# A change to a kernel

A Trainium2 kernel in Tile. Each change is traced through the code before it is run; then its result is given, and at the end why.

## The inputs

From the reference program:

~~~python
D_MODEL = 1024
BATCH = 1
SEQ = 512
DEPTH = 1
D_MIX = D_MODEL
D_SSM = D_MIX // 2
D_FNO = D_MIX - D_SSM
SSM_GROUP = 16
N_SSM_GROUPS = D_SSM // SSM_GROUP
SSM_STATE = 64
N_FOURIER_GROUPS = 4
FOURIER_GROUP = D_FNO // N_FOURIER_GROUPS
DT_MIN = 1e-3
DT_MAX = 1e-1
PEER_HEADS = 8
PEER_NKEYS = 128
PEER_EXPERTS = PEER_NKEYS * PEER_NKEYS
PEER_TOPK = 16
PEER_QDIM = 256
PEER_HALF = PEER_QDIM // 2
PEER_BLOCK = 128
RMS_EPS = 1e-6
kernel_name = "hybrid_s5_fnet_peer_encoder_block"
~~~

The reference program's inputs, by name, type and shape:

~~~text
x: float32 [1, 512, 1024]
norm1_g: float32 [1, 1024]
w_in: float32 [1, 1024, 1024]
ssm_a_re: float32 [1, 2, 32, 64]
ssm_a_im: float32 [1, 2, 32, 64]
ssm_log_step: float32 [1, 2, 32]
ssm_b_re: float32 [1, 2, 32, 64, 16]
ssm_b_im: float32 [1, 2, 32, 64, 16]
ssm_c_re: float32 [1, 2, 32, 16, 64]
ssm_c_im: float32 [1, 2, 32, 16, 64]
ssm_d: float32 [1, 32, 16]
w_glu: float32 [1, 512, 512]
w_fourier: float32 [1, 4, 128, 128]
w_out: float32 [1, 1024, 1024]
norm2_g: float32 [1, 1024]
w_query: float32 [1, 1024, 2048]
sub_keys: float32 [1, 8, 2, 128, 128]
expert_u: float32 [1, 16384, 1024]
expert_v: float32 [1, 16384, 1024]
final_g: float32 [1024]
~~~

## The kernel

This version passes the check below. Parts that the changes do not touch are left out, as marked.

~~~python
import math
from contextlib import ExitStack
import numpy as np
import concourse.bass as bass
import concourse.tile as tile
from concourse import mybir
from concourse.masks import make_identity
FT = mybir.dt.float32
FR = mybir.dt.float32r
I32 = mybir.dt.int32
U32 = mybir.dt.uint32
AF = mybir.ActivationFunctionType
OP = mybir.AluOpType
AX = mybir.AxisListType
S, D = 512, 1024
NT = S // 128
KD = D // 128
NGRP, PST, CG = 32, 64, 16
TC = 8
NCH = S // TC
HEADS, TOPK = 8, 16
# ... lines 22 to 25 left out
TD = NDENSE * 128
JA = 90
IG = 8
# ... lines 29 to 47 left out
POSITIONS = [[n for n, (a, b) in enumerate(CANDS) if (a + 1) * (b + 1) <= r1] for _, r1 in RANKS]
C1 = 6.28125
C2 = float(np.float32(2 * math.pi - C1))
C3 = float(np.float32(2 * math.pi - C1 - float(np.float32(2 * math.pi - C1))))
PI_LO = 3.1415925
def bc(ap, shape):
    return ap.to_broadcast(shape)
def build(ctx, tc, A, dbg=None, stop=None):
    nc = tc.nc
    ve, se, ge, te = nc.vector, nc.scalar, nc.gpsimd, nc.tensor
    consts = ctx.enter_context(tc.tile_pool(name="consts", bufs=1))
    keep = ctx.enter_context(tc.tile_pool(name="keep", bufs=1))
    blk = ctx.enter_context(tc.tile_pool(name="blk", bufs=2))
# ... lines 61 to 63 left out
    dram = ctx.enter_context(tc.tile_pool(name="dram", bufs=1, space=bass.MemoryType.DRAM))
# ... lines 65 to 68 left out
    def acc_stage(bufs, fixed=None):
        accs.close()
        acc_pool[:] = accs.enter_context(tc.tile_pool(name="pacc", bufs=bufs, space=bass.MemoryType.PSUM)), bufs
        if fixed:
            return accs.enter_context(tc.tile_pool(name=fixed, bufs=1, space=bass.MemoryType.PSUM)).tile([128, 512], FT, name=fixed)
    def mm_bank():
        return bank("mm", 2)
    def misc_bank():
        return bank("misc", 2)
    def mm3(ps, ah, al, bh, bl, first, last):
        te.matmul(ps, lhsT=ah, rhs=bh, start=first, stop=False)
        te.matmul(ps, lhsT=ah, rhs=bl, start=False, stop=False)
        te.matmul(ps, lhsT=al, rhs=bh, start=False, stop=last)
    pace = [None]
    def split(raw, shape, hi, lo, eng=None):
        se.activation(hi, raw, AF.Copy)
        ins = (eng or ve).tensor_tensor(lo, raw, hi.bitcast(FT), OP.subtract)
# ... lines 86 to 89 left out
    ident = consts.tile([128, 128], FT, name="ident")
    make_identity(nc, ident)
    eps = consts.tile([128, 1], FT, name="eps")
    ve.memset(eps, EPS)
    ssd = consts.tile([128, 4], FT, name="ssd")
    nc.sync.dma_start(ssd, A["ssm_d"])
    xv = A["x"].rearrange("(k j) d -> j k d", j=TC)
    ov = A["out"].rearrange("(k j) d -> j k d", j=TC)
    def load_x(pool):
        x = [pool.tile([128, D], FT, name=f"x{i}") for i in range(NT)]
# ... lines 100 to 103 left out
    def rstd_of(ss):
        r = keep.tile([128, 1], FT, tag="rstd", bufs=4, name="rstd")
        se.activation(r, ss, AF.Sqrt, bias=eps, scale=1.0 / D)
        ve.reciprocal(r, r)
        return r
    def sumsq(xt, scr):
        ss = keep.tile([128, 1], FT, tag="ss", bufs=4, name="ss")
        se.activation(scr, xt, AF.Square, accum_out=ss)
        return ss
    def row(pool, name, tag=None, bufs=1):
        t = pool.tile([128, D], FT, name=name, tag=tag or name, bufs=bufs)
        nc.sync.dma_start(t, bass.AP(tensor=A[name].tensor, offset=A[name].offset, ap=[[0, 128], [1, D]]))
        return t
    def normed(xt, out, g, scr=None):
        r = rstd_of(sumsq(xt, out if scr is None else scr))
        ve.scalar_tensor_tensor(out, xt, r, g, op0=OP.mult, op1=OP.mult)
    def turned_parts(t, hi, lo, i, bank=misc_bank):
        cs = slice(i * 128, (i + 1) * 128)
        pss = []
        for k in range(0, KD, 4):
            ps = bank()
            for a in range(4):
                te.transpose(ps[:, a * 128:(a + 1) * 128], t[:, (k + a) * 128:(k + a + 1) * 128], ident)
            pss.append(ps[:, :].rearrange("p (k t) -> p k t", k=4))
        for k, src in zip(range(0, KD, 4), pss):
            se.activation(hi[:, k:k + 4, cs], src, AF.Copy)
            ve.tensor_tensor(lo[:, k:k + 4, cs], src, hi[:, k:k + 4, cs].bitcast(FT), OP.subtract)
    left = ExitStack()
    ygp = left.enter_context(tc.tile_pool(name="ygp", bufs=1))
    fpl = left.enter_context(tc.tile_pool(name="fT", bufs=1))
    s5 = ExitStack()
    sc = s5.enter_context(tc.tile_pool(name="s5c", bufs=1, side="right"))
    sw = s5.enter_context(tc.tile_pool(name="s5w", bufs=1, side="right"))
    pro = ExitStack()
    sp = pro.enter_context(tc.tile_pool(name="pro", bufs=1))
    ctx.enter_context(tc.manual_schedule())
    hs_ = ExitStack()
    hp = hs_.enter_context(tc.tile_pool(name="hT", bufs=1, side="right"))
    hTh = hp.tile([128, KD, S], FR, name="hTh")
    hTl = hp.tile([128, KD, S], FR, name="hTl")
    zpair = [ygp.tile([128, 2, S], FT, tag=f"z{q}", name=f"zc{q}") for q in range(2)]
    zc = [zpair[q // 2][:, q % 2] for q in range(4)]
    yg = zc
    zd = dram.tile([4, TC, 128, NCH], FT, name="zd")
    yd = dram.tile([4, 128, 8, NCH], FT, name="yd")
    kd = dram.tile([8, CG, 4, (2 * TC - 1) * CG], FT, name="kd")
    def load(pool, name, shape, src=None, queue=None):
        t = pool.tile(shape, FT, name=name)
        (queue or nc.sync).dma_start(t, A[name] if src is None else src)
        return t
    def w_raw(c):
        raw = blk.tile([128, 1024], FT, tag="raw", bufs=3, name="raw")
        nc.sync.dma_start(raw.rearrange("p (k c) -> p k c", k=KD),
                          A["w_in"][:, c * 128:(c + 1) * 128].rearrange("(k p) c -> p k c", p=128))
        return raw
    def w_parts(raw, eng=None):
        h, l = (blk.tile([128, 1024], FR, tag=t, bufs=3, name=t) for t in ("whi", "wlo"))
        split(raw, None, h, l, eng)
        return [t.rearrange("p (k c) -> p k c", k=KD) for t in (h, l)]
    def zT(ps, w, ts=slice(0, S)):
        h, l = w
        for k in range(KD):
            mm3(ps[:, ts], h[:, k], l[:, k], hTh[:, k, ts], hTl[:, k, ts], k == 0, k == KD - 1)
# ... lines 167 to 185 stand in the diff
    lam = load(sp, "ssm_lam", [128, 3, G])
    are, aim, lst = (lam[:, c] for c in range(3))
    def load_tile(i):
        xt = sw.tile([128, D], FT, tag="v", bufs=3, name="xt") if i < 3 else sw.tile([128, D], FT, tag="win", name="xt")
        for h in range(2):
            nc.sync.dma_start(xt[h * 64:(h + 1) * 64], xv[2 * i + h])
        return xt
    xt = [load_tile(0)]
    g1 = row(sw, "norm1_g", tag="winT", bufs=2)
    xt.append(load_tile(1))
    raws = [w_raw(0)]
    xt.append(load_tile(2))
    raws.append(w_raw(1))
    xt.append(load_tile(3))
# ... lines 200 to 207 stand in the diff
    ve.tensor_tensor(dre, are, step, OP.mult)
    r1 = sp.tile([128, G], FT, name="r1")
# ... lines 210 to 216 stand in the diff
    for m in range(6):
        ve.tensor_scalar(ang[:, 1 + m], ang[:, 0], float(TC * 2 ** m), None, op0=OP.mult)
    rnd = sp.tile([128, NA, G], FT, name="rnd")
    ve.tensor_scalar(rnd, ang, 1.0 / (2 * math.pi), MAGIC, op0=OP.mult, op1=OP.add)
    ve.tensor_scalar(rnd, rnd, MAGIC, None, op0=OP.subtract)
    for c in (C1, C2, C3):
        ve.scalar_tensor_tensor(ang, rnd, -c, ang, op0=OP.mult, op1=OP.add)
    ve.tensor_scalar(ang, ang, PI_LO, -PI_LO, op0=OP.min, op1=OP.max)
    csn = sp.tile([128, 2, NA, G], FT, name="csn")
# ... lines 226 to 254 stand in the diff
    ve.tensor_tensor(pw[:, 0, 1], r1, csn[:, 0, 0], OP.mult)
    ve.tensor_tensor(pw[:, 1, 1], r1, csn[:, 1, 0], OP.mult)
# ... lines 257 to 289 stand in the diff
    ve.tensor_tensor(den[:, 0], den[:, 0], den[:, 1], OP.add)
    ve.reciprocal(den[:, 0], den[:, 0])
# ... lines 292 to 298 stand in the diff
    def z_fourier(g, w, ks):
        if ks.start == 0:
            zf[g] = acc_bank()
        ps = zf[g]
        h, l = w
        for k in ks:
            mm3(ps, h[:, k], l[:, k], hTh[:, k], hTl[:, k], k == 0, k == KD - 1)
        if ks.stop == KD:
            h = fpl.tile([128, S], FR, tag=f"fTh{g}", name="fTh")
            l = fpl.tile([128, S], FR, tag=f"fTl{g}", name="fTl")
            se.activation(h, ps, AF.Copy)
# ... lines 310 to 359 stand in the diff
            se.activation(kb0[:, a2:a2 + 2], pv2[32:48, :, TC * CG:(TC + 1) * CG], AF.Copy)
        ve.tensor_tensor(kf[0:16, :, 0:CG], kf[0:16, :, 0:CG], kb0, OP.add)
        nc.sync.dma_start(kd[n, :, :, 0:(TC - 1) * CG], kf[32:48, :, CG:TC * CG])
        nc.sync.dma_start(kd[n, :, :, (TC - 1) * CG:], kf[0:16, :, 0:TC * CG])
    def toeplitz(n):
        toep = sw.tile([128, GQ, TC * CG], FT, name="toep", bufs=2)
        for g in range(GQ):
            src = kd[n, :, g]
            nc.sync.dma_start(toep[:, g], bass.AP(tensor=src.tensor, offset=src.offset,
# ... lines 369 to 420 stand in the diff
    ends = {}
    def states_load(n, pool=sw, tag="yT"):
        if n % 2:
            yT = ends[n] = pool.tile([128, S], FT, tag=tag, name="yT")
            nc.sync.dma_start(yT.rearrange("r (i k) -> r i k", i=TC), yd[n // 2].rearrange("(i c) g k -> (c g) i k", i=TC))
    def states_end(n):
        if n % 2:
            q, yT = n // 2, ends.pop(n)
            ve.scalar_tensor_tensor(yT, zc[q], ssd[:, q:q + 1], yT, op0=OP.mult, op1=OP.add)
# ... lines 430 to 441 stand in the diff
        fstate["a"] = ash, asl
    traw = {}
    def table_load(i):
        traw[i] = raw = blk.tile([128, 2, 512], FT, tag="raw", bufs=3, name="raw")
        nc.sync.dma_start(raw, A["dft_t"][:, i * 128:(i + 1) * 128].rearrange("c p t -> p c t"))
    def table(i, c):
        h = fp.tile([128, 512], FR, tag=f"tbh{c}", name="tbh")
        l = fp.tile([128, 512], FR, tag=f"tbl{c}", name="tbl")
        split(traw[i][:, c], None, h, l, ge)
        fstate["tab", c] = h, l
    def columns(i):
        ash, asl = fstate["a"]
        pqh = fp.tile([128, 4, 2, 128], FR, tag="pqh", name="pqh")
        pql = fp.tile([128, 4, 2, 128], FR, tag="pql", name="pql")
        for a2 in range(2):
            ps = mm_bank()
            for a in range(2):
                g = 2 * a2 + a
                cs = slice(i * 128, (i + 1) * 128)
                mm3(ps[:, a * 256:(a + 1) * 256], fT[g][0][:, cs], fT[g][1][:, cs],
                    ash[:, g].rearrange("p c d -> p (c d)"), asl[:, g].rearrange("p c d -> p (c d)"), True, True)
            dh, dl = (t[:, 2 * a2:2 * a2 + 2].rearrange("p g c d -> p (g c d)") for t in (pqh, pql))
            se.activation(dh, ps, AF.Copy)
            ve.tensor_tensor(dl, ps, dh.bitcast(FT), OP.subtract)
        fstate["pq"] = pqh, pql
    def rows(i, c):
        (th, tl), (pqh, pql) = fstate["tab", c], fstate["pq"]
        if i + c == 0:
            fstate["acc"] = [acc_bank() for _ in range(4)]
        fac = fstate["acc"]
        for g in range(4):
            mm3(fac[g], pqh[:, g, c], pql[:, g, c], th, tl, i + c == 0, i == NT - 1 and c == 1)
    w.append(w_parts(raws[3]))
# ... lines 475 to 477 left out
    for q in range(2):
        zT(zp[q], w[q], slice(256, 512))
        z_ssm(q, zp[q])
    raws = [w_raw(4), w_raw(5)]
    inputs(0)
    zT(zp[2], w[2])
    w.append(w_parts(raws[0]))
    z_ssm(2, zp[2])
    turned_in(0)
    weights_in(1)
    zT(zp[3], w[3])
    kernels(0)
    toeplitz(0)
    weights_out(1)
    weights_turn(1)
    z_ssm(3, zp[3])
    w = w[4]
    states_in(0)
    wg, yp, mix = [], [], {}
    graw = {}
    def glu_load(k):
        graw[k] = raw = blk.tile([128, 2, 512], FT, tag="raw", bufs=3, name="raw")
        nc.sync.dma_start(raw, A["w_glu"][k * 128:(k + 2) * 128].rearrange("(a p) c -> p a c", a=2))
    def glu_weights(k):
        h = gp.tile([128, 512], FR, name=f"wgh{k}")
        l = gp.tile([128, 512], FR, name=f"wgl{k}")
        split(graw[k // 2 * 2][:, k % 2], None, h, l, ge)
        wg.append((h, l))
    def glu_input(k, eng=None):
        h, l = ((gp.tile([128, S], FR, name=f"yg{p}{k}") if k < 3 else fp.tile([128, S], FR, tag=f"pq{p}", name="yg"))
                for p in "hl")
        split(yg[k], None, h, l, eng)
        yp.append((h, l))
# ... lines 511 to 516 stand in the diff
        if n == 0:
            z_fourier(0, w, range(0, 4))
        turned_in(n + 1)
        scan(n)
        if n:
            states_load(n - 1)
        if n < 2:
            raws.append(w_raw(6 + n))
        if n + 2 < 8:
            weights_in(n + 2)
        if 0 < n < 3:
            z_fourier(n, w, range(0, 4))
        elif n == 3:
            z_fourier(n, w, range(0, KD))
            hs_.close()
            fp = left.enter_context(tc.tile_pool(name="fo", bufs=1))
            gp = left.enter_context(tc.tile_pool(name="glu", bufs=1))
            fourier_weights()
        elif n:
            rows(n - 4, 0)
        kernels(n + 1)
        toeplitz(n + 1)
        if n + 2 < 8:
            weights_out(n + 2)
        if n > 3:
            table(n - 3, 0)
        if n < 3:
            z_fourier(n, w, range(4, 8))
            w = w_parts(raws[n + 1])
        elif n > 3:
            rows(n - 4, 1)
            table(n - 3, 1)
            if n < 6:
                table_load(n - 2)
# ... lines 551 to 565 left out
        if n == 6:
            glu_weights(2)
            glu_weights(3)
            glu_input(0, ge)
            glu_input(1, ge)
            glu_input(2, ge)
        states_in(n + 1)
        states_out(n)
    def wo_raw(k):
        raw = blk.tile([128, 1024], FT, tag="raw", bufs=3, name="raw")
        nc.sync.dma_start(raw, A["w_out"][k * 128:(k + 1) * 128])
        return raw
    def wo_parts(raw, eng, pool=None):
        h, l = ((pool or blk).tile([128, 1024], FR, tag=t, bufs=4 if pool else 3, name=t) for t in ("whi", "wlo"))
        split(raw, None, h, l, eng)
# ... lines 581 to 583 left out
    wo = {k: wo_parts(wr[k], ge) for k in (4, 5)}
    rows(3, 0)
    rows(3, 1)
    fac = fstate["acc"]
    ga = [mm_bank(), mm_bank()]
    def glu(cs, ks):
        for c in cs:
            for k in ks:
                o = slice(c * 128, (c + 1) * 128)
# ... lines 593 to 600 left out
    hnat = hpool.tile([128, D], FT, name="hnat")
    ms = left.enter_context(tc.tile_pool(name="ms", bufs=1))
    ga += [misc_bank(), misc_bank()]
    glu((2, 3), range(3))
    for g in range(4):
        h = fpl.tile([128, S], FR, tag=f"fTh{g}", name="mfh")
        l = fpl.tile([128, S], FR, tag=f"fTl{g}", name="mfl")
        se.activation(h, fac[g], AF.Copy)
        ve.tensor_tensor(l, fac[g], h.bitcast(FT), OP.subtract)
# ... lines 610 to 614 left out
    wo[7] = wo_parts(wr[7], ge, ms)
    wr = {k: wo_raw(k) for k in (0, 1)}
    def wo_part(i, k, first, last):
        cs = slice(i * 128, (i + 1) * 128)
        for f in range(2):
            fs = slice(f * 512, (f + 1) * 512)
            mm3(po[i][f], mix[k][0][:, cs], mix[k][1][:, cs], wo[k][0][:, fs], wo[k][1][:, fs], first, last)
    po = {i: [acc_bank() for _ in range(2)] for i in range(2)}
    states_end(7)
    glu_input(3)
    sg = [fp.tile([128, 2, S], FT, tag=t, name="sg") for t in ("ash", "asl")]
    se.activation(sg[0][:, 0, 0:1], eps, AF.Sigmoid)
    for n, k in enumerate((4, 5, 6, 7)):
# ... lines 628 to 630 left out
    mg = [tuple(fp.tile([128, S], FR, tag=f"tb{p}{c}", name="mg") for p in "hl") for c in range(2)]
    mg2 = [fp.tile([128, 2, S], FR, tag=f"pq{p}", name="mg") for p in "hl"]
    mg += [tuple(t[:, c] for t in mg2) for c in range(2)]
    for c in range(4):
        se.activation(sg[c // 2][:, c % 2], ga[c], AF.Sigmoid)
    wo[0] = wo_parts(wr[0], ge, ms)
    wo[1] = wo_parts(wr[1], ge, ms)
    wr = {k: wo_raw(k) for k in (2, 3)}
    for c in range(4):
        ve.tensor_tensor(sg[c // 2][:, c % 2], sg[c // 2][:, c % 2], yg[c], OP.mult)
        mix[c] = mg[c]
        split(sg[c // 2][:, c % 2], None, *mix[c])
    for i, new in ((2, mm_bank), (3, misc_bank)):
        po[i] = [new() for _ in range(2)]
    for n, k in enumerate((6, 7, 4, 5)):
        for i in range(2, 4):
            wo_part(i, k, n == 0, False)
    wo[2] = wo_parts(wr[2], ge, ms)
# ... lines 649 to 663 left out
    st = {}
# ... lines 665 to 667 left out
    T, V, G = [0.0], [0.0], [0.0]
    def on_ve(us):
        V[0] = max(V[0], T[0]) + us
    def on_ge(us):
        G[0] = max(G[0], T[0]) + us
    start = None
    def block_tile(tag, dt):
        return blk.tile([128, 1024], dt, tag=tag, bufs=3, name=tag)
    def load_gates(g, n):
        if n == 0:
            st["g", g] = vpool.tile([128, TD, IG], FT, tag="gb", bufs=2, name="gb")
        ts = slice(n * TD // 4, (n + 1) * TD // 4)
        nc.sync.dma_start(st["g", g][:, ts], gd[g, :, ts])
    def load(p):
        kind, b = seq[p]
        st["raw", p] = raw = block_tile("raw", FT)
        if kind == "v":
            nc.sync.dma_start(raw, A["expert_v"][b * 128:(b + 1) * 128])
            if b not in FRESH and b not in HELD:
                st["p", b] = pt = vpool.tile([128, TD], FT, tag="pre", bufs=5, name="pre")
                nc.sync.dma_start(pt, pre_d[KEPT.index(b)])
            if b == 0:
                for n in range(4):
                    load_gates(0, n)
            elif 2 <= b % IG <= 5 and b // IG + 1 < 128 // IG:
                load_gates(b // IG + 1, b % IG - 2)
            return
        src = A["w_query"][:, b * 128:(b + 1) * 128].rearrange("(k p) c -> p k c", p=128) if kind == "q" else A["expert_uT"][b]
        nc.sync.dma_start(raw.rearrange("p (k c) -> p k c", k=KD), src)
    def parts(p):
        kind, b = seq[p]
        raw, h, l = st.pop(("raw", p)), block_tile("whi", FR), block_tile("wlo", FR)
        st["hl", p] = h, l
        if kind != "v":
            if max(G[0], T[0]) + LOWP <= T[0] + STEP[seq[max(p - 2, 0)][0]] + STEP[seq[p - 1][0]]:
                split(raw, None, h, l, ge)
                on_ge(LOWP)
                on_ve(HELDUP)
            else:
                split(raw, None, h, l)
# ... lines 708 to 710 left out
        pt, gb = st.pop(("p", b)), st["g", b // IG]
        ah = vpool.tile([128, TD], FR, tag="ah", bufs=3, name="ah")
        al = vpool.tile([128, TD], FR, tag="al", bufs=3, name="al")
        st["a", b] = ah, al
        ve.tensor_tensor(pt, pt, gb[:, :, b % IG], OP.mult)
        split(raw, None, h, l)
        split(pt, None, ah, al)
    def product(p):
        kind, b = seq[p]
        if ("ps", p) in st:
            return
        h, l = st.pop(("hl", p))
        if kind == "v":
            last.append((b, *st.pop(("a", b)), h, l))
            if 128 - LAST <= b < 127:
                return
            for i in range(NDENSE):
                cs = slice(i * 128, (i + 1) * 128)
                for f in range(2):
                    fs = slice(f * 512, (f + 1) * 512)
# ... lines 731 to 736 left out
        st["ps", p] = ps = mm_bank()
        for k in range(KD):
            mm3(ps[:, :n], h[:, k], l[:, k], h2h[:, k, :n], h2l[:, k, :n], k == 0, k == KD - 1)
    def early(ps):
        yield
        for p in ps:
            st["ps", p] = mm_bank()
        for n in range(2):
            ts = slice(n * 256, (n + 1) * 256)
            for p in ps:
                h, l = (t.rearrange("p (k c) -> p k c", k=KD) for t in st["hl", p])
                for k in range(KD):
                    mm3(st["ps", p][:, ts], h[:, k], l[:, k], h2h[:, k, ts], h2l[:, k, ts], k == 0, k == KD - 1)
            yield
    def after(p):
        kind, b = seq[p]
        if kind == "q":
            st["qT", b] = qT = qpool.tile([128, S], FT, tag="qT", bufs=2, name="qT")
            se.activation(qT, st.pop(("ps", p)), AF.Copy)
        elif kind == "u":
# ... lines 757 to 760 left out
            se.activation(pt, st.pop(("ps", p))[:, :TD], AF.Gelu)
            if p < PA and b not in HELD:
                nc.scalar.dma_start(pre_d[KEPT.index(b)], pt)
            else:
                st["p", b] = pt
    def added(i):
        for f in range(2):
            fs = slice(f * 512, (f + 1) * 512)
            ve.tensor_tensor(x[i][:, fs], po[i][f], x[i][:, fs], OP.add)
    load(0)
    load(1)
    ahead = early((0, 1))
    for i in range(NT):
# ... lines 774 to 778 left out
        xn[i] = hnat if i >= NDENSE else ygp.tile([128, D], FT, tag=f"z{i % 2}", name="xn")
        normed(x[i], xn[i], g2)
# ... lines 781 to 793 left out
    gpool = ctx.enter_context(tc.tile_pool(name="gpool", bufs=2))
    tk = ExitStack()
    topk = tk.enter_context(tc.tile_pool(name="topk", bufs=1))
    NI = A["iota"].shape[0]
    ramp = topk.tile([128, 4 * 4 * NCAND], FT, tag="one", name="ramp")[:, :NI]
    nc.sync.dma_start(ramp, bass.AP(tensor=A["iota"].tensor, offset=A["iota"].offset, ap=[[0, 128], [1, NI]]))
    iota = acc_stage(3, "iota")
    se.activation(iota[:, :NI], ramp, AF.Copy)
# ... lines 802 to 806 left out
    qpool = qk.enter_context(tc.tile_pool(name="query", bufs=1))
    keys = qpool.tile([128, 16, 128], FT, name="keys")
    nc.sync.dma_start(keys, A["sub_keys"])
    tiles = [*range(NDENSE, NT), *range(NDENSE)]
    def best(rows):
        for k in (slice(0, 8), slice(8, 16)):
            for out, pos, src in rows:
                ve.max(out[:, k], src)
            for out, pos, src in rows:
                ve.max_index(pos[:, k], out[:, k], src)
            if k.start == 0:
                for out, pos, src in rows:
                    ve.match_replace(src, out[:, k], src, NEG)
# ... lines 820 to 822 left out
    def later(us, emit):
        due.append((max(V[0], T[0]) + us, emit))
# ... lines 825 to 828 left out
    def choose(i, nh):
# ... lines 830 to 834 left out
        for h0 in range(0, HEADS, nh):
            while heads[0] < h0 + nh:
                yield None
            hs = slice(h0, h0 + nh)
            cs = slice(2 * h0, 2 * h0 + 2 * nh)
# ... lines 840 to 843 left out
            ve.tensor_scalar(iv[:, :, 0], iv[:, :, 0], 128.0, None, op0=OP.mult)
            cand = topk.tile([128, HEADS, NCAND], FT, tag="cand", name="cand")[:, :nh]
            cide = [topk.tile([128, HEADS, len(p)], FT, tag=f"cide{len(p)}", name="cide")[:, :nh] for p in POSITIONS]
            for dst, src, n in ((cand, vv, TOPK), *((c, iv, r1) for c, (_, r1) in zip(cide, RANKS))):
                o = a = 0
                while a < n:
# ... lines 850 to 853 left out
                    ve.tensor_tensor(out, bc(src[:, :, 1, None, 0:m], shr), bc(src[:, :, 0, a:a + r, None], shr), OP.add)
# ... lines 855 to 863 left out
            shp = [128, nh, TOPK]
            ve.tensor_tensor(gate[:, hs], top, bc(top[:, :, 0:1], shp), OP.subtract)
            later(1, lambda hs=hs: se.activation(gate[:, hs], gate[:, hs], AF.Exp))
            posf = topk.tile([128, HEADS, TOPK], FT, tag="posf", name="posf")[:, :nh]
            ve.tensor_copy(posf, pos)
            for (r0, r1), ce, o in zip(RANKS, cide, (128, 128 + len(POSITIONS[0]), 0)):
                m = ce.shape[2]
                for h in range(0, nh, 4):
# ... lines 872 to 876 left out
                    ve.tensor_tensor(one, bc(iota[:, None, None, o:o + m], shq), bc(posf[:, h:h + g, r0:r1, None], shq), OP.is_equal)
                    yield cost
                    ve.tensor_tensor(one, one, bc(ce[:, h:h + g, None, :], shq), OP.mult)
                    yield cost
                    ve.tensor_reduce(eid[:, h0 + h:h0 + h + g, r0:r1], one, AX.X, OP.add)
# ... lines 882 to 885 left out
            def share(hs=hs, shp=shp):
                on_ve(0.6)
                gs_ = topk.tile([128, HEADS], FT, tag="gs", bufs=2, name="gs")
                ve.tensor_reduce(gs_[:, :shp[1]], gate[:, hs], AX.X, OP.add)
                ve.reciprocal(gs_[:, :shp[1]], gs_[:, :shp[1]])
                ve.tensor_tensor(gate[:, hs], gate[:, hs], bc(gs_[:, :shp[1], None], shp), OP.mult)
# ... lines 892 to 904 left out
    def turn(i):
        df, gate = sel.pop(i)
        ps = misc_bank()
        te.transpose(ps[:, 0:128], df[:, 0], ident)
        te.transpose(ps[:, 128:256], df[:, 1], ident)
        te.transpose(ps[:, 256:384], gate.rearrange("p h k -> p (h k)"), ident)
        turned[i] = tT = topk.tile([128, 3, 128], FT, tag="tT", bufs=3, name="tT")
        se.activation(tT.rearrange("p c t -> p (c t)"), ps[:, :384], AF.Copy)
    TS = 16
    hots = []
    stages = {}
    def spread(i, t0):
        tT = turned[i]
        hot = topk.tile([128, 2, 4, 128], FT, tag="hot", bufs=NHOT, name="hot")
        shp = [128, 2, 4, 128]
        ve.tensor_tensor(hot, bc(iota[:, None, None, :128], shp), bc(tT[:, 0:2, t0:t0 + 4, None], shp), OP.is_equal)
# ... lines 921 to 923 left out
    def weigh(upto):
        while fresh and fresh[0][0] <= upto:
            _, i, t0, hot = fresh.pop(0)
            tT = turned[i]
            for a in range(4):
                se.activation(hot[:, 0, a], hot[:, 0, a], AF.Copy, scale=tT[:, 2, t0 + a:t0 + a + 1])
# ... lines 930 to 934 left out
    def gates4():
        i, t0, hot = hots.pop(0)
        T[0] += GATES
        ps = acc_bank()
        for a in range(4):
            te.matmul(ps[:, a * 128:(a + 1) * 128], lhsT=hot[:, 1, a], rhs=hot[:, 0, a], start=True, stop=True)
# ... lines 941 to 944 left out
        se.activation(stg[:, :, o:o + 4].rearrange("p i t e -> p t i e"),
                      ps[:, :].rearrange("p (t i e) -> p t i e", t=4, e=IG), AF.Copy)
        if o + 4 == TS:
            t1 = i * 128 + t0 + 4 - TS
            nc.scalar.dma_start(gd[:, :, t1:t1 + TS].rearrange("g p t e -> p g (t e)"),
# ... lines 950 to 964 left out
    def work():
        chosen, made = choices(), spreads()
        for us in made:
            if us is None:
                us = next(chosen, None)
            yield us
# ... lines 971 to 974 left out
    def gathered(i):
# ... lines 976 to 978 left out
        def fetch(n):
            if n < len(order):
                on_ge(ADDRESS)
                table, m = order[n]
                rows[n] = row = gpool.tile([128, D], FT, tag="row", bufs=NROW, name="row")
                ge.indirect_dma_start(out=row[:, :], out_offset=None, in_=A[table],
# ... lines 985 to 988 left out
        for n, (table, m) in enumerate(order):
            hs = slice(m, m + TOPK)
            if table == "expert_u":
                scr = gpool.tile([128, D], mybir.dt.bfloat16, tag="gscr", bufs=1, name="gscr")
                ve.scalar_tensor_tensor(scr, rows.pop(n), 1.0, hnat, op0=OP.mult, op1=OP.mult, accum_out=pr[:, m:m + 1])
                on_ve(ROW)
                if m % TOPK == TOPK - 1:
                    hs = slice(m + 1 - TOPK, m + 1)
                    later(1, lambda hs=hs: se.activation(pr[:, hs], pr[:, hs], AF.Gelu))
            else:
                if m % TOPK == 0:
                    ve.tensor_tensor(pr[:, hs], pr[:, hs], gt[:, hs], OP.mult)
                ve.scalar_tensor_tensor(x[i], rows.pop(n), pr[:, m:m + 1], x[i], op0=OP.mult, op1=OP.add)
# ... lines 1002 to 1004 left out
    gather = (None for i in range(NDENSE, NT) for _ in gathered(i))
# ... lines 1006 to 1011 left out
    def scores(c):
        qT, kt = st.pop(("qT", c)), keys[:, c]
        pp = misc_bank()
        for i in range(NT):
            te.matmul(pp[:, i * 128:(i + 1) * 128], lhsT=qT[:, i * 128:(i + 1) * 128], rhs=kt, start=True, stop=True)
        so = qpool.tile([128, NT, 128], FT, tag="so", bufs=3, name="so")
        se.activation(so.rearrange("p i k -> p (i k)"), pp, AF.Copy)
        st["so", c] = so
    def final(i):
        if not fin:
            fin.append(row(vpool, "final_g"))
        r = rstd_of(sumsq(x[i], vpool.tile([128, D], mybir.dt.bfloat16, name="scr")))
        ve.scalar_tensor_tensor(x[i], x[i], r, fin[0], op0=OP.mult, op1=OP.mult)
# ... lines 1025 to 1028 left out
    def planned(ahead):
        while V[0] < T[0] + ahead:
            us = next(todo, None)
            if us is None:
                break
            on_ve(us)
    never = math.inf
    for p in range(-4, N):
        if p + 4 == PA:
            for us in todo:
                if us is None:
# ... lines 1040 to 1048 left out
            vpool = ctx.enter_context(tc.tile_pool(name="vpool", bufs=2))
            acc = [[acc_bank() for _ in range(2)] for _ in range(2)] + [[misc_bank() for _ in range(2)]]
        overdue(T[0])
        gates(T[0])
        if 1 < p + 4 < N:
            load(p + 4)
# ... lines 1055 to 1063 left out
        if 2 <= p <= 17:
            so = st.pop(("so", p - 2))
# ... lines 1066 to 1084 left out
    for i in range(NDENSE):
        for f in range(2):
            fs = slice(f * 512, (f + 1) * 512)
            ve.tensor_tensor(x[i][:, fs], acc[i][f], x[i][:, fs], OP.add)
        final(i)
def layouts(inputs):
# ... lines 1091 to 1094 left out
    perm = np.arange(512).reshape(4, 8, CG).transpose(0, 2, 1).reshape(-1)
    cols = np.concatenate([perm, np.arange(512, 1024)])
    t = np.arange(S).reshape(NCH, TC).T.reshape(-1)
    ph = np.outer(t, t) % S * (2 * np.pi / S)
    qc = np.outer(np.arange(128), np.arange(128)) % 128 * (2 * np.pi / 128)
    arr = {
# ... lines 1101 to 1107 left out
        "ssm_b": np.stack([a[f"ssm_b_{n}"][0].transpose(0, 2, 1, 3).reshape(128, NGRP, CG) for n in ("re", "im")], 1),
        "ssm_c": np.stack([a[f"ssm_c_{n}"][0].transpose(0, 3, 1, 2).reshape(128, NGRP, CG) for n in ("re", "im")], 1),
        "ssm_d": c(a["ssm_d"][0].reshape(512)[perm].reshape(4, 128).T),
        "w_glu": c(a["w_glu"][0][perm][:, perm]),
        "w_fourier": c(a["w_fourier"][0]),
# ... lines 1113 to 1118 left out
        "dft_c": (np.concatenate([np.cos(qc), np.sin(qc)], 1) / 256).astype(np.float32),
# ... lines 1120 to 1123 left out
def kernel(**inputs):
# ... lines 1125 to 1128 left out
    A = {n: nc.dram_tensor(f"in_{n}_dram", v.shape, mybir.dt.from_np(v.dtype), kind="ExternalInput").ap()
         for n, v in arr.items()}
    A["out"] = nc.dram_tensor("out_0_dram", [S, D], FT, kind="ExternalOutput").ap()
    with tile.TileContext(nc) as tc, ExitStack() as ctx:
        build(ctx, tc, A)
    r = run_bass_kernel_spmd(nc, [{f"in_{n}_dram": v for n, v in arr.items()}], core_ids=[0])
    return r.results[0]["out_0_dram"].reshape(1, S, D)
~~~

## The check

Each version is built for the chip and then run in the instruction-level simulator with its race detector on. The run must end, and the outputs must be finite and agree with the reference within bounds. A version can fail by a data race, a semaphore race, a deadlock, NaN or inf, wrong values, a read of memory that it has not written, or a refusal by the build. The simulator fills memory that was never written with NaN and refuses most reads of bytes that still belong to an earlier tile. Tile gives a tile its slot at its first write; tiles of one tag take their slots in the order in which the code first writes them, while other ready work may be reordered; a deadlock over slots is found when the kernel is built. The race detector takes semaphore waits and drains, with what follows from them, as order. Queue order serves between TensorE's matmuls and transposes, except in the row-tile case below; on another engine it does not order a compute instruction's write after an earlier compute instruction's read, whatever the distance. It also counts as data races, when nothing orders them, two engines on one PSUM bank and 32-partition quadrant, reads included; two matmuls from different row tiles of one tiling mode into one bank and quadrant; and two Pool instructions in which different Q7 cores both read or both write the same 16 partitions, the cores being counted from each operand's start partition. A wait on an engine's compute instruction covers its earlier compute instructions. Most reads of SBUF or PSUM bytes last written under another tensor's name are refused, padding included.

## Change 1, to the kernel above

~~~diff
--- before.py
+++ after.py
@@ -167,19 +167,16 @@
     def z_ssm(q, ps):
         se.activation(zc[q], ps, AF.Copy)
         nc.scalar.dma_start(zd[q].rearrange("j r k -> r j k"), zc[q].rearrange("r (j k) -> r j k", j=TC)[:, ::-1])
-    def cmul(pool, ore, oim, ar, ai, br, bi, shape, conj_b=False, neg_im=False, eng=None):
-        e = eng or ve
-        t1, t2 = (pool.tile(shape, FT, tag=f"{'gm' if eng else 'cm'}{c}", name=f"cm{c}") for c in (1, 2))
+    def cmul(ore, oim, ar, ai, br, bi, shape, conj_b=False, eng=None):
+        e, tag = (eng, "gm") if eng else (ve, "cm")
+        tmp = sw.tile([128, 2, math.prod(shape[1:])], FT, tag=tag, name=tag)
+        t1, t2 = (tmp[:, c] if len(shape) == 2 else tmp[:, c].rearrange("p (a b) -> p a b", a=shape[1]) for c in range(2))
         e.tensor_tensor(t1, ar, br, OP.mult)
         e.tensor_tensor(ore, ai, bi, OP.mult)
         e.tensor_tensor(ore, t1, ore, OP.add if conj_b else OP.subtract)
         e.tensor_tensor(t2, ai, br, OP.mult)
         e.tensor_tensor(oim, ar, bi, OP.mult)
-        if neg_im:
-            flat = (lambda t: t.rearrange("p g n c -> p (g n c)")) if len(shape) == 4 else (lambda t: t)
-            ve.scalar_tensor_tensor(flat(oim), flat(t2), -1.0, flat(oim), op0=OP.mult, op1=OP.subtract)
-        else:
-            e.tensor_tensor(oim, t2, oim, OP.subtract if conj_b else OP.add)
+        e.tensor_tensor(oim, t2, oim, OP.subtract if conj_b else OP.add)
     G = NGRP
     warm = consts.tile([128, 1], FT, name="warm")
     se.activation(warm, eps, AF.Exp)
@@ -200,8 +197,6 @@
     raws.append(w_raw(2))
     (bre, bim), (cre, cim) = ((t[:, 0], t[:, 1]) for t in (load(p, n, [128, 2, G, CG]) for p, n in ((sc, "ssm_b"), (sp, "ssm_c"))))
     raws.append(w_raw(3))
-    wf = load(sc, "w_fourier", [128, 4, 128], A["w_fourier"].rearrange("g q d -> q g d"))
-    dch = load(sc, "dft_c", [128, 256])
     step = sp.tile([128, G], FT, name="step")
     se.activation(step, lst, AF.Exp)
     dre = sp.tile([128, G], FT, name="dre")
@@ -210,7 +205,7 @@
     se.activation(r1, dre, AF.Exp)
     r8 = sc.tile([128, G], FT, name="r8")
     se.activation(r8, dre, AF.Exp, scale=float(TC))
-    se.activation(warm, eps, AF.Sqrt)
+    se.activation(warm, eps, AF.Sin)
     NA = 7
     ang = sp.tile([128, NA, G], FT, name="ang")
     ve.tensor_tensor(ang[:, 0], aim, step, OP.mult)
@@ -226,29 +221,43 @@
     cang = sp.tile([128, NA, G], FT, name="cang")
     ve.scalar_tensor_tensor(cang, ang, -1.0, ang, op0=OP.mult, op1=OP.max)
     ve.tensor_scalar(cang, cang, -1.0, math.pi / 2, op0=OP.mult, op1=OP.add)
+    se.activation(csn[:, 1], ang, AF.Sin)
+    se.activation(csn[:, 0], cang, AF.Sin)
     rot = sc.tile([128, 2, G, NCH], FT, name="rot")
-    ve.memset(rot[:, 0, :, 0:1], 1.0)
-    ve.memset(rot[:, 1, :, 0:1], 0.0)
+    ge.memset(rot[:, 0, :, 0:1], 1.0)
+    ge.memset(rot[:, 1, :, 0:1], 0.0)
+    for m in range(6):
+        for c in range(2):
+            se.activation(rot[:, c, :, 2 ** m], csn[:, c, 1 + m], AF.Copy)
+    se.activation(warm, eps, AF.Sqrt)
+    def turns(m, gs, eng=None):
+        n = 2 ** m
+        shp = [128, gs.stop - gs.start, n - 1]
+        cmul(rot[:, 0, gs, n + 1:2 * n], rot[:, 1, gs, n + 1:2 * n], rot[:, 0, gs, 1:n], rot[:, 1, gs, 1:n],
+             bc(rot[:, 0, gs, n:n + 1], shp), bc(rot[:, 1, gs, n:n + 1], shp), shp, eng=eng)
+    for m in range(1, 5):
+        turns(m, slice(0, G))
+    for h in range(2):
+        gs = slice(h * G // 2, (h + 1) * G // 2)
+        turns(5, gs, ge)
     pw = sp.tile([128, 2, TC + 1, G], FT, name="pw")
     ve.memset(pw[:, 0, 0], 1.0)
     ve.memset(pw[:, 1, 0], 0.0)
     GQ = 4
-    W = NCH + 1
     bbs = [sw.tile([128, 2, GQ, 48], FT, name=f"bb{n}") for n in range(2)]
     for t in bbs:
         ge.memset(t, 0.0)
+    usp = [sw.tile([128, 8, NCH + 2], FT, name=f"us{n}") for n in range(2)]
+    for t in usp:
+        ge.memset(t[:, :, 0:1], 0.0)
+        ge.memset(t[:, :, NCH + 1:], 0.0)
     zp = [acc_bank() for _ in range(4)]
     w = []
     for i in range(NT):
-        normed(xt[i], xt[i], g1, sw.tile([128, D], mybir.dt.bfloat16, tag="cm2", name="scr"))
+        normed(xt[i], xt[i], g1, sw.tile([128, D], mybir.dt.bfloat16, tag="cm", name="scr"))
         if i:
             turned_parts(xt[i - 1], hTh, hTl, i - 1)
             w.append(w_parts(raws[i - 1], ge))
-    se.activation(csn[:, 1], ang, AF.Sin)
-    se.activation(csn[:, 0], cang, AF.Sin)
-    for m in range(6):
-        for c in range(2):
-            se.activation(rot[:, c, :, 2 ** m], csn[:, c, 1 + m], AF.Copy)
     se.activation(warm, eps, AF.Gelu)
     for q in range(2):
         zT(zp[q], w[q], slice(0, 256))
@@ -257,33 +266,22 @@
     n = 1
     while n < TC:
         shp = [128, n, G]
-        cmul(sw, pw[:, 0, n + 1:2 * n + 1], pw[:, 1, n + 1:2 * n + 1], pw[:, 0, 1:n + 1], pw[:, 1, 1:n + 1],
+        cmul(pw[:, 0, n + 1:2 * n + 1], pw[:, 1, n + 1:2 * n + 1], pw[:, 0, 1:n + 1], pw[:, 1, 1:n + 1],
              bc(pw[:, 0, n:n + 1], shp), bc(pw[:, 1, n:n + 1], shp), shp)
         n *= 2
     turned_parts(xt[3], hTh, hTl, 3)
-    def turns(m, gs, eng):
-        n = 2 ** m
-        shp = [128, gs.stop - gs.start, n - 1]
-        cmul(sw, rot[:, 0, gs, n + 1:2 * n], rot[:, 1, gs, n + 1:2 * n], rot[:, 0, gs, 1:n], rot[:, 1, gs, 1:n],
-             bc(rot[:, 0, gs, n:n + 1], shp), bc(rot[:, 1, gs, n:n + 1], shp), shp, eng=eng)
-    for m in range(1, 4):
-        turns(m, slice(0, G), ge)
-    pe_ = sp.tile([128, 2, TC + 1, G], FT, name="pe_")
-    pi = sc.tile([128, 2, TC, G], FT, name="pi")
-    shp = [128, TC + 1, G]
-    cmul(sw, pe_[:, 0], pe_[:, 1], pw[:, 0], pw[:, 1],
-         bc(csn[:, 0, 1:2], shp), bc(csn[:, 1, 1:2], shp), shp, conj_b=True)
-    for c in range(2):
-        ve.tensor_copy(pi[0:64, c], pe_[0:64, c, 0:TC])
-        ve.tensor_copy(pi[64:128, c], pe_[64:128, c, TC:0:-1])
-    pv = sc.tile([128, 2, TC + 1, G], FT, name="pv")
-    ve.tensor_copy(pv[0:64], pw[0:64])
-    for c in range(2):
-        ve.tensor_copy(pv[64:128, c], pw[64:128, c, ::-1])
+    pi = sc.tile([128, 3, TC, G], FT, name="pi")
+    for c, (src, sign) in enumerate(((1, -1.0), (0, 1.0), (1, 1.0))):
+        ve.tensor_scalar(pi[0:64, c], pw[0:64, src, 0:TC], sign, None, op0=OP.mult)
+        ve.tensor_scalar(pi[64:128, c], pw[64:128, src, TC:0:-1], sign, None, op0=OP.mult)
+    pv = sc.tile([128, 3, TC + 1, G], FT, name="pv")
+    for c, (src, sign) in enumerate(((0, 1.0), (1, -1.0), (0, -1.0))):
+        se.activation(pv[0:64, c], pw[0:64, src], AF.Copy, scale=sign)
+        se.activation(pv[64:128, c], pw[64:128, src, ::-1], AF.Copy, scale=sign)
     kap = sp.tile([128, 2, G], FT, name="kap")
     num = sp.tile([128, G], FT, name="num")
     ve.tensor_scalar(num, pw[:, 0, 1], -1.0, None, op0=OP.add)
-    cmul(sw, kap[:, 0], kap[:, 1], num, pw[:, 1, 1], are, aim, [128, G], conj_b=True)
+    cmul(kap[:, 0], kap[:, 1], num, pw[:, 1, 1], are, aim, [128, G], conj_b=True)
     den = sp.tile([128, 2, G], FT, name="den")
     ve.tensor_tensor(den[:, 0], are, are, OP.mult)
     ve.tensor_tensor(den[:, 1], aim, aim, OP.mult)
@@ -292,7 +290,7 @@
     ve.tensor_tensor(kap, kap, bc(den[:, 0:1], [128, 2, G]), OP.mult)
     ck = sc.tile([128, 2, G, CG], FT, name="ck")
     shp = [128, G, CG]
-    cmul(sw, ck[:, 0], ck[:, 1], cre, cim, bc(kap[:, 0, :, None], shp), bc(kap[:, 1, :, None], shp), shp)
+    cmul(ck[:, 0], ck[:, 1], cre, cim, bc(kap[:, 0, :, None], shp), bc(kap[:, 1, :, None], shp), shp)
     pro.close()
     fT = []
     zf = {}
@@ -310,50 +308,53 @@
             ve.tensor_tensor(l, ps, h.bitcast(FT), OP.subtract)
             fT.append((h, l))
     s5v, s5i, s5t, s5k, s5u, s5x = ({} for _ in range(6))
+    def products(e, tag, out, ar, ai, p, gs):
+        n = p.shape[2]
+        shp = [128, GQ, 2 * n, CG]
+        tmp = sw.tile(shp, FT, tag=tag, name=tag)
+        o = out.rearrange("p g c n i -> p g (c n) i")
+        pa, pb = (p[:, c:c + 2].rearrange("p c n g -> p (c n) g")[:, :, gs].rearrange("p m g -> p g m") for c in (0, 1))
+        e.tensor_tensor(o, bc(ar[:, gs, None, :], shp), bc(pa[:, :, :, None], shp), OP.mult)
+        e.tensor_tensor(tmp, bc(ai[:, gs, None, :], shp), bc(pb[:, :, :, None], shp), OP.mult)
+        e.tensor_tensor(o, o, tmp, OP.add)
     def weights_out(n):
         gs = slice(n * GQ, (n + 1) * GQ)
-        v = sw.tile([128, 2, GQ, TC + 1, CG], FT, name="v", bufs=3)
-        shp = [128, GQ, TC + 1, CG]
-        pvq = pv[:, :, :, gs].rearrange("p c n g -> p c g n")
-        cmul(sw, v[:, 0], v[:, 1], bc(ck[:, 0, gs, None, :], shp), bc(ck[:, 1, gs, None, :], shp),
-             bc(pvq[:, 0, :, :, None], shp), bc(pvq[:, 1, :, :, None], shp), shp, neg_im=True)
+        v = sw.tile([128, GQ, 2, TC + 1, CG], FT, name="v", bufs=3)
+        products(ve, "cm", v, ck[:, 0], ck[:, 1], pv, gs)
         bb = bbs[n % 2]
         for c, t in ((0, bre), (1, bim)):
             se.activation(bb[0:64, c, :, 0:16], t[0:64, gs], AF.Copy)
             se.activation(bb[64:128, c, :, 32:48], t[64:128, gs], AF.Copy)
-        rc = sw.tile([128, GQ, W], FT, name="rc", bufs=2)
-        se.activation(rc, bc(r8[:, gs, None], [128, GQ, W]), AF.Copy)
-        s5v[n] = v, bb, rc
+        rc = sw.tile([128, 2, GQ, NCH], FT, name="rc", bufs=2)
+        se.activation(rc, bc(r8[:, None, gs, None], [128, 2, GQ, NCH]), AF.Copy)
+        sg = sw.tile([128, 2, GQ, NCH], FT, name="sg", bufs=2)
+        for c, sign in enumerate((1.0, -1.0)):
+            se.activation(sg[:, c], rot[:, 1, gs], AF.Copy, scale=sign)
+        s5v[n] = v, bb, rc, sg
     def weights_in(n):
         gs = slice(n * GQ, (n + 1) * GQ)
-        win = s5i[n] = sw.tile([128, 2, GQ, TC, CG], FT, name="win")
-        shp = [128, GQ, TC, CG]
-        piq = pi[:, :, :, gs].rearrange("p c n g -> p c g n")
-        cmul(sw, win[:, 0], win[:, 1], bc(bre[:, gs, None, :], shp), bc(bim[:, gs, None, :], shp),
-             bc(piq[:, 0, :, :, None], shp), bc(piq[:, 1, :, :, None], shp), shp, eng=ge)
+        win = s5i[n] = sw.tile([128, GQ, 2, TC, CG], FT, name="win")
+        products(ge, "gm", win, bim, bre, pi, gs)
     def weights_turn(n):
-        gs = slice(n * GQ, (n + 1) * GQ)
-        turns(4, gs, ge)
-        turns(5, gs, ge)
-        ge.memset(s5v[n][2][:, :, 0:1], 0.0)
+        ge.memset(s5v[n][2][:, :, :, 0:1], 0.0)
     def turned_in(n):
         win = s5i.pop(n)
         winT = s5t[n] = sw.tile([128, 2, GQ, 128], FT, name="winT", bufs=2)
         for c in range(2):
             ps = mm_bank()
             for a in range(GQ):
-                te.transpose(ps[:, a * 128:(a + 1) * 128], win[:, c, a].rearrange("p n c -> p (n c)"), ident)
+                te.transpose(ps[:, a * 128:(a + 1) * 128], win[:, a, c].rearrange("p n c -> p (n c)"), ident)
             se.activation(winT[:, c].rearrange("p g n -> p (g n)"), ps, AF.Copy)
     def kernels(n):
-        v, bb, rc = s5v[n]
+        v, bb = s5v[n][:2]
         kf = sw.tile([48, GQ, (TC + 1) * CG], FT, name="kf")
-        kb0 = sw.tile([16, GQ, CG], FT, name="kb0")
+        kb0 = kf[0:16, :, TC * CG:]
         for a2 in range(0, GQ, 2):
             ps = mm_bank()
             for a in range(2):
                 o = ps[:48, a * 256:a * 256 + (TC + 1) * CG]
                 for c in range(2):
-                    te.matmul(o, lhsT=bb[:, c, a2 + a], rhs=v[:, c, a2 + a].rearrange("p n c -> p (n c)"),
+                    te.matmul(o, lhsT=bb[:, c, a2 + a], rhs=v[:, a2 + a, c].rearrange("p n c -> p (n c)"),
                               start=c == 0, stop=c == 1)
             pv2 = ps[:, :].rearrange("p (a n) -> p a n", a=2)
             se.activation(kf[:, a2:a2 + 2], pv2[:48, :, 0:(TC + 1) * CG], AF.Copy)
@@ -369,52 +370,50 @@
                                                   ap=[[CG, TC], [GQ * (2 * TC - 1) * CG, CG], [1, TC * CG]]))
         s5k[n] = toep
     def inputs(q):
-        us = s5u[q] = sw.tile([128, 8, NCH], FT, name="us", bufs=2)
-        nc.sync.dma_start(us, zd[q].rearrange("j (c g) k -> (j c) g k", g=8))
+        us = s5u[q] = usp[q % 2]
+        nc.sync.dma_start(us[:, :, 1:NCH + 1], zd[q].rearrange("j (c g) k -> (j c) g k", g=8))
+    s5b = []
     def states_in(n):
-        gs = slice(n * GQ, (n + 1) * GQ)
         q, go = n // 2, n % 2 * GQ
         winT = s5t.pop(n)
         u = s5u[q][:, go:go + GQ]
-        b = misc_bank()
-        bv = b[:, :].rearrange("p (c g k) -> p c g k", c=2, g=GQ)
+        if not s5b:
+            s5b.extend(misc_bank()[:, :].rearrange("p (c g k) -> p c g k", c=2, g=GQ) for _ in range(2))
+        bv = s5b[0]
         for g in range(GQ):
             for c in range(2):
-                te.matmul(bv[0:64, c, g], lhsT=winT[:, c, g, 0:64], rhs=u[:, g], start=True, stop=True)
-                te.matmul(bv[64:128, c, g], lhsT=winT[:, c, g, 64:128], rhs=u[:, g, ::-1], start=True, stop=True)
-        s5x[n] = bv, u
+                te.matmul(bv[0:64, c, g], lhsT=winT[:, c, g, 0:64], rhs=u[:, g, 0:NCH], start=True, stop=True)
+                te.matmul(bv[64:128, c, g], lhsT=winT[:, c, g, 64:128], rhs=u[:, g, NCH + 1:1:-1], start=True, stop=True)
+        s5x[n] = u[:, :, 1:NCH + 1]
     def scan(n):
         gs = slice(n * GQ, (n + 1) * GQ)
-        bv, u = s5x[n]
+        bv, st = s5b
         rc = s5v[n][2]
-        shp = [128, GQ, NCH]
-        bt = sw.tile([128, 2, GQ * W], FT, name="bt", bufs=2)
-        btv = bt.rearrange("p c (g w) -> p c g w", w=W)
-        ve.memset(btv[:, :, :, 0:1], 0.0)
-        cmul(sw, btv[:, 0, :, 1:], btv[:, 1, :, 1:], bv[:, 0], bv[:, 1], rot[:, 0, gs], rot[:, 1, gs], shp, conj_b=True)
-        st = sw.tile([128, 2, GQ * W], FT, name="st")
-        for c in range(2):
-            ve.tensor_tensor_scan(st[:, c], rc.rearrange("p g w -> p (g w)"), bt[:, c], 0.0, OP.mult, OP.add)
-        stv = st.rearrange("p c (g w) -> p c g w", w=W)[:, :, :, :NCH]
-        sx = sw.tile([128, 2, GQ, NCH], FT, name="sx", bufs=2)
-        rq = [rot[:, c, gs] for c in range(2)]
-        ta, tb = (sw.tile(shp, FT, tag=f"cm{c}", name=f"cm{c}") for c in (1, 2))
-        for c, oper in ((0, OP.subtract), (1, OP.add)):
-            ve.tensor_tensor(ta, stv[:, c], rq[0], OP.mult)
-            ve.tensor_tensor(tb, stv[:, 1 - c], rq[1], OP.mult)
-            ve.tensor_tensor(sx[0:64, c], ta[0:64], tb[0:64], oper)
-            ve.tensor_tensor(sx[64:128, c, :, ::-1], ta[64:128], tb[64:128], oper)
-        s5x[n] = u, sx
+        shp = [128, 2, GQ, NCH]
+        cosines, sines = bc(rot[:, 0:1, gs], shp), s5v[n][3]
+        tm = sw.tile(shp, FT, name="tm")
+        ve.tensor_tensor(tm, bv, cosines, OP.mult)
+        ve.tensor_tensor(bv, bv, sines, OP.mult)
+        ve.tensor_tensor(st, tm, bv[:, ::-1], OP.subtract)
+        flat = st.rearrange("p c g k -> p (c g k)")
+        ve.tensor_tensor_scan(flat, rc.rearrange("p c g k -> p (c g k)"), flat, 0.0, OP.mult, OP.add)
+        tm = sw.tile(shp, FT, name="tm")
+        ve.tensor_tensor(tm, st, cosines, OP.mult)
+        ve.tensor_tensor(st, st, sines, OP.mult)
+        sx = sw.tile(shp, FT, name="sx", bufs=2)
+        ve.tensor_tensor(sx[0:64], tm[0:64], st[0:64, ::-1], OP.add)
+        ve.tensor_tensor(sx[64:128, :, :, ::-1], tm[64:128], st[64:128, ::-1], OP.add)
+        s5x[n] = s5x[n], sx
     def states_out(n):
         q, go = n // 2, n % 2 * GQ
         u, sx = s5x.pop(n)
         v, toep = s5v.pop(n)[0], s5k.pop(n)
-        py = misc_bank()
+        py = s5b[1].rearrange("p c g k -> p (c g k)")
         for g in range(GQ):
             o = py[:, g * NCH:(g + 1) * NCH]
             te.matmul(o, lhsT=toep[:, g], rhs=u[:, g], start=True, stop=False)
             for c in range(2):
-                te.matmul(o, lhsT=v[:, c, g, 1:].rearrange("p n c -> p (n c)"), rhs=sx[:, c, g], start=False, stop=c == 1)
+                te.matmul(o, lhsT=v[:, g, c, 1:].rearrange("p n c -> p (n c)"), rhs=sx[:, c, g], start=False, stop=c == 1)
         ys = sw.tile([128, GQ, NCH], FT, name="ys")
         se.activation(ys.rearrange("p g k -> p (g k)"), py[:, :GQ * NCH], AF.Copy)
         nc.scalar.dma_start(yd[q, :, go:go + GQ], ys)
@@ -430,12 +429,17 @@
             se.activation(yg[q], yT, AF.Gelu)
             dump(f"yg{q}", yg[q])
     fstate = {}
+    def fourier_load():
+        fstate["w"] = raw = blk.tile([128, 1024], FT, tag="raw", bufs=3, name="raw")
+        nc.sync.dma_start(raw[:, 0:512].rearrange("q (g d) -> q g d", g=4), A["w_fourier"].rearrange("g q d -> q g d"))
+        nc.sync.dma_start(raw[:, 512:768], A["dft_c"])
     def fourier_weights():
+        wf, dch = fstate["w"][:, 0:512], fstate["w"][:, 512:768]
         ash = fp.tile([128, 4, 2, 128], FR, tag="ash", name="ash")
         asl = fp.tile([128, 4, 2, 128], FR, tag="asl", name="asl")
         for c in range(2):
             ps = acc_bank()
-            te.matmul(ps, lhsT=dch[:, c * 128:(c + 1) * 128], rhs=wf.rearrange("q g d -> q (g d)"), start=True, stop=True)
+            te.matmul(ps, lhsT=dch[:, c * 128:(c + 1) * 128], rhs=wf, start=True, stop=True)
             psv = ps[:, :].rearrange("p (g d) -> p g d", g=4)
             se.activation(ash[:, :, c], psv, AF.Copy)
             ve.tensor_tensor(asl[:, :, c], psv, ash[:, :, c].bitcast(FT), OP.subtract)
@@ -511,6 +515,8 @@
     for n in range(7):
         if n % 2 == 0 and n < 6:
             inputs(n // 2 + 1)
+        if n == 2:
+            fourier_load()
         if n == 3:
             table_load(0)
             table_load(1)
~~~

### Trace

1. Hunks in order.
- `cmul` loses `pool` and `neg_im`; its two temporaries become one `sw` tile, tag `cm` or `gm`.
- `wf` and `dch` leave `sc`; `warm` is activated with Sin earlier.
- `rot` is built completely before the norms; `turns(5)` runs on `ge` in halves. `usp` tiles [128,8,66] get zero edges. `scr` moves to tag `cm`.
- `pi` and `pv` become three-plane signed tables; `pe_` goes.
- `products` replaces `cmul` for `v` and `win`, whose layout is now g before c. `rc` becomes [128,2,4,64], `sg` is new, `kb0` becomes a view of `kf`.
- `inputs` fills `usp`; two misc banks become lasting `s5b`; `scan` works in PSUM; `states_out` writes `s5b[1]`.
- `fourier_load` puts both weights in a `raw` tile at n == 2.

2. `cmul` shapes. For [128,32] the `tmp` is [128,2,32] and the slices stay flat. For turns m=4: 2*32*15*4 = 3840 B on `cm`; for m=5 halves: 2*16*31*4 = 3968 B on `gm`. The tags' largest tiles are 4*18*16*4 = 4608 B and 4*16*16*4 = 4096 B. Outputs never alias inputs, since `n + 1:2 * n` is disjoint from `1:n` and from `n`. No call with `neg_im` is left in the print.

3. Is `rot` whole before use? Index 0 is memset; 1,2,4,8,16,32 come from `csn[:, c, 1 + m]`, and both Sin lines precede. m=1 fills 3, m=2 fills 5..7, m=3 9..15, m=4 17..31, m=5 33..63 for groups 0..15, then 16..31. The `sg` copy reads it later, ordered by Tile's tracking.

4. Does dropping `pe_` change the phase? Before, the scan gave sum over j<k of r^(k-1-j) b[j] conj(rot[j]), and the conj(csn 1) factor repaired the phase. Now `rhs=u[:, g, 0:NCH]` starts on the zero edge, so bv[k] = b[k-1] is turned by conj(rot[k]). Turned back by rot[k], b[j] has phase k-1-j. The two agree. Backward, `NCH + 1:1:-1` is 65..2, 64 elements: zero, u[63], ..., u[1]. That matches too.

5. Signs. For `v`: `pv` planes are Re, -Im, -Re. Plane 0 is ckre*Re - ckim*Im; plane 1 is -ckre*Im - ckim*Re, the negated imaginary part as `neg_im` gave. For `win` (ar=bim, ai=bre; planes -Im, Re, Im): plane 0 is bre*Re - bim*Im, plane 1 bim*Re + bre*Im. `TC:0:-1` gives 8..1, eight rows. Each operand has three free dims, as the replaced calls had.

6. `scan`. `sines` is (+s,-s). `bv*sines` = (br s, -bi s); `tm - bv[:, ::-1]` = (br c + bi s, bi c - br s), which is conj. Afterwards `tm + st[::-1]` = (sr c - si s, si c + sr s), which is times rot. Group resets: `rc[..., 0:1]` is zeroed by `ge.memset(s5v[n][2][:, :, :, 0:1], 0.0)`, at all eight k=0 places, so one 512-long scan separates c and g. The call `weights_turn(1)` is printed; the calls for the others are left out.

7. Legality in PSUM. Every VectorE instruction has one PSUM input (`bv`, `bv`, `bv[:, ::-1]`, `flat`, `st`, `st`, `st`, `st`) with an SBUF partner, in line with the Trainium skill's PSUM page, which allows one; writes are fp32. The scan in place reads each element at the address it writes. `ge` touches no PSUM.

8. Could written-bits spoil `py` in a bank that VectorE used as `st`? Each g begins `start=True` and finishes its two further matmuls before the next g; the clearing start therefore hits no open group. `bv` uses only single start/stop matmuls. VectorE leaves the bits alone.

9. Are the misc banks exhausted? misc has 2 slots. `s5b[0]` is first written in `states_in(0)`, `s5b[1]` in `scan(0)`. The last earlier misc users printed are `turned_parts` calls, all before. `turned_in` and `kernels` use mm. The next printed misc users are `ga += [misc_bank(), misc_bank()]`. Line 581 to 600 gaps hold `scan(7)` and `states_out(7)`; their place is unseen, but the old ones read `sw` tiles too. Within a trip: `states_in(n+1)` overwrites bv after `scan(n)`; `states_out(n)` needs `sx`, the last reader of st; `scan(n+1)` writes st after the ScalarE copy of py. Tile has these as dependencies on one tile each.

10. `usp` reuse. Trip 2 calls `inputs(2)` into usp[0]; its last reader `states_out(1)` was issued in trip 1. Trip 4 writes usp[1] after `states_out(3)`. The DMA covers 1..64 only, so edges 0 and 65 stay zero from the memsets.

11. `kb0 = kf[0:16, :, TC * CG:]`: the wide copy writes these columns first, then the second activation replaces them from rows 32:48. Stores send columns 0..127 of rows 0..15 and 16..127 of rows 32..47, so the overlay is never sent.

12. Raw slots (3). Trip 2 start: raw 7 and the Fourier tile live. `w_parts(raws[3])` ends raw 7 in trip 2. Trip 3: Fourier, table 0, table 1 are three; `fourier_weights()` then reads the first. Bytes 0..767 floats are written by the two DMAs and only those are read. No cycle in the printed lines.

13. Other slots: `sg` and `rc` (2) are rewritten by `weights_out(n+2)` after `scan(n)`. `tm` has one slot; the second tile follows the last read of the first. `v` keeps 3.

14. Space after `fp` and `gp` open. blk 36864, z 8192, fT 16384, fp 24576, gp 28672: 114688. sc: 4096+128+16384+3072+3456+4096 = 31232. sw: v 13824, win 4096, winT 8192, cm 4608, gm 4096, bb 3072, us 4224, rc 4096, sg 4096, toep 4096, kf 2304, sx 4096, tm 2048, ys 1024, yT 2048 = 65920. With consts 608 and keep 256 the sum is 212704 B against about 212,800 B. It fits by about 100 B. Growth over the old version is 1792 - 896 = 896 B. During the prologue the sum is near 204500 B. An unseen small tile could break this; none is known.

15. Forecast. No fault was met. The tightest point is the space at trip 3, closed by the byte sum with little margin. The riskiest new access is the in-place scan on `s5b[1]`, shared with `py`; it is closed by `py = s5b[1].rearrange(...)` being the same tile, with `sx` between the two uses. A pass is expected, with a build refusal for space as the leading alternative.

Verdict before the run: it passes the check (chance of passing: 81 in 100).

### Result

The version passed the check. It also gave the right result on a Trainium2 chip.

## Why change 1 passed

A near version was refused by the build:

~~~text
ValueError: Not enough space for pool "glu" with 28 kb per partition, max_allocated=0 in MemoryType.SB. There was 20 kb per partition left
  Pool allocated at kernel.py:542
  line 1141, in kernel: with tile.TileContext(nc) as tc, ExitStack() as ctx:
~~~

From that version to this one (the hunks that bear on the fault; 3 others are left out):

~~~diff
--- before.py
+++ after.py
@@ -168,7 +168,8 @@
         se.activation(zc[q], ps, AF.Copy)
         nc.scalar.dma_start(zd[q].rearrange("j r k -> r j k"), zc[q].rearrange("r (j k) -> r j k", j=TC)[:, ::-1])
-    def cmul(pool, ore, oim, ar, ai, br, bi, shape, conj_b=False, neg_im=False, eng=None):
-        e = eng or ve
-        t1, t2 = (pool.tile(shape, FT, tag=f"{'gm' if eng else 'cm'}{c}", name=f"cm{c}") for c in (1, 2))
+    def cmul(ore, oim, ar, ai, br, bi, shape, conj_b=False, eng=None):
+        e, tag = (eng, "gm") if eng else (ve, "cm")
+        tmp = sw.tile([128, 2, math.prod(shape[1:])], FT, tag=tag, name=tag)
+        t1, t2 = (tmp[:, c] if len(shape) == 2 else tmp[:, c].rearrange("p (a b) -> p a b", a=shape[1]) for c in range(2))
         e.tensor_tensor(t1, ar, br, OP.mult)
         e.tensor_tensor(ore, ai, bi, OP.mult)
@@ -237,5 +234,5 @@
         n = 2 ** m
         shp = [128, gs.stop - gs.start, n - 1]
-        cmul(sw, rot[:, 0, gs, n + 1:2 * n], rot[:, 1, gs, n + 1:2 * n], rot[:, 0, gs, 1:n], rot[:, 1, gs, 1:n],
+        cmul(rot[:, 0, gs, n + 1:2 * n], rot[:, 1, gs, n + 1:2 * n], rot[:, 0, gs, 1:n], rot[:, 1, gs, 1:n],
              bc(rot[:, 0, gs, n:n + 1], shp), bc(rot[:, 1, gs, n:n + 1], shp), shp, eng=eng)
     for m in range(1, 5):
@@ -258,5 +255,5 @@
     w = []
     for i in range(NT):
-        normed(xt[i], xt[i], g1, sw.tile([128, D], mybir.dt.bfloat16, tag="cm2", name="scr"))
+        normed(xt[i], xt[i], g1, sw.tile([128, D], mybir.dt.bfloat16, tag="cm", name="scr"))
         if i:
             turned_parts(xt[i - 1], hTh, hTl, i - 1)
@@ -294,5 +291,5 @@
     ck = sc.tile([128, 2, G, CG], FT, name="ck")
     shp = [128, G, CG]
-    cmul(sw, ck[:, 0], ck[:, 1], cre, cim, bc(kap[:, 0, :, None], shp), bc(kap[:, 1, :, None], shp), shp)
+    cmul(ck[:, 0], ck[:, 1], cre, cim, bc(kap[:, 0, :, None], shp), bc(kap[:, 1, :, None], shp), shp)
     pro.close()
     fT = []
@@ -352,5 +349,5 @@
         v, bb = s5v[n][:2]
         kf = sw.tile([48, GQ, (TC + 1) * CG], FT, name="kf")
-        kb0 = sw.tile([16, GQ, CG], FT, name="kb0")
+        kb0 = kf[0:16, :, TC * CG:]
         for a2 in range(0, GQ, 2):
             ps = mm_bank()
~~~

Space was the narrowest place. When `gp` opens, the printed tiles, padded to 32 B, total 212704 B, against about 212,800 B (the SBUF page's ≈208 KiB). That leaves about 100 B.

Three things keep it there. `tmp = sw.tile([128, 2, math.prod(shape[1:])], FT, tag=tag, name=tag)` puts the temporaries of `cmul` on the `cm` and `gm` tags that `products` already sizes at 4608 B and 4096 B. `kb0 = kf[0:16, :, TC * CG:]` needs no tile, and the bf16 `scr` is on tag `cm` too.

The near version kept separate tags `cm1`, `cm2`, `gm1` and `gm2` beside them:
- `ck` sets `cm1` at 2048 B, and `ck` and the bf16 `scr` each put `cm2` at 2048 B.
- The halves of `turns(5, gs, ge)` need 16*31*4 = 1984 B for each of `gm1` and `gm2`.
- `kb0` took 256 B.

Together that is 8320 B. Before "glu" opens, this version has about 28,800 B left, and the near one about 20,500 B, the message's "20 kb" against "28 kb". The earlier stage with `sp` and `hT` open sums to 204512 B, or 212832 B in the near version, which explains why the refusal came only at "glu".

The deciding rule comes from the tiles' sizes in the code and from the message: a tag reserves its largest tile times its slots.

The trace in hindsight. The forecast was right. Step 14 decided it: its 212704 B recounts exactly, and the near version's "20 kb" agrees with it. Step 2 gave the tag sizes that make the sharing free, and step 11 showed why `kb0` may lie in `kf`.

One false count, step 14: "1792 - 896 = 896 B". The old `rc` of 1040 B pads to 1056 B, so `sw` grows by 1760 B and the total by 864 B.

Step 9's place for `scan(7)` and `states_out(7)` was a guess, and step 6 lacked most `weights_turn` calls. Step 7's in-place scan in PSUM rested on no stated rule. The result settles these for this kernel, and the doubt over an unseen small tile too.

To carry over. When a change adds a helper with its own temporaries beside an old one in a nearly full SBUF, sum every tag's largest padded tile times its slots at each stage where pools open, and check whether old and new temporaries share tags.
